# Two mixed sequence layers, a modulated attention block and product-key experts

A Trainium2 kernel in Tile, and a series of changes to it. Each change is traced through the code, then its result is given.

The kernel keeps the residual `XT` in SBUF with features on partitions, and runs `layer` twice, then the block in `second`, then the expert stage in `peer`. Most weights are loaded through tag `w`, split into a high and a low part by `wsplit`, and multiplied by three matmuls per product into PSUM tiles of tags such as `acc`; ScalarE and VectorE evacuate the results. `second` is a generator, and hooks inside layer 1 issue its first four segments between that layer's stages, while `modulation` returns `prep` and six parts that fill eight columns of `modt` each. Data dependencies follow the order in which the code issues reads and writes, and `at` only sets a scheduling priority. A tile's slot returns to its tag after every access to the tile is done, and most tags of pool `b1` have one slot.

## The inputs

The reference program's inputs, by name, type and shape:

~~~text
x: float32 [1, 256, 1024]
positions: int32 [1, 256]
norm_g: float32 [2, 1024]
w_in: float32 [2, 1024, 4376]
b_gate: float32 [2, 24]
cmp_pos: float32 [2, 2, 32, 64]
cmp_w1: float32 [2, 2, 2048, 256]
cmp_w2: float32 [2, 2, 256, 64]
lru_conv_w: float32 [2, 4, 512]
lru_conv_b: float32 [2, 512]
lru_w_a: float32 [2, 8, 64, 64]
lru_b_a: float32 [2, 512]
lru_w_i: float32 [2, 8, 64, 64]
lru_b_i: float32 [2, 512]
lru_lam: float32 [2, 512]
conv_dw_w: float32 [2, 31, 512]
conv_dw_b: float32 [2, 512]
conv_ln_g: float32 [2, 512]
conv_ln_b: float32 [2, 512]
conv_w_pw2: float32 [2, 512, 512]
w_out: float32 [2, 1536, 1024]
final_g: float32 [1024]
c_2: float32 [1, 1024]
ctx_2: float32 [1, 256, 1024]
c_ctx_2: float32 [1024]
w_ada_2: float32 [1, 1024, 6144]
b_ada_2: float32 [1, 6144]
g_norm1_2: float32 [1, 1024]
w_in_2: float32 [1, 1024, 2000]
g_cq_2: float32 [1, 256]
w_uq_2: float32 [1, 256, 768]
g_ckv_2: float32 [1, 128]
w_ukv_2: float32 [1, 128, 1024]
g_qn_2: float32 [1, 192]
g_kn_2: float32 [1, 192]
conv_qk_2: float32 [1, 3, 512]
b_igate_2: float32 [1, 2, 4]
b_fgate_2: float32 [1, 2, 4]
g_mlstm_2: float32 [1, 512]
w_out_2: float32 [1, 1024, 1024]
g_norm2_2: float32 [1, 1024]
w_pq_2: float32 [1, 1024, 2048]
sub_keys_2: float32 [1, 8, 2, 128, 128]
expert_u_2: float32 [1, 16384, 1024]
expert_v_2: float32 [1, 16384, 1024]
~~~

## The kernel

This version passes the check below. Parts that the changes do not touch are left out, as marked.

~~~python
import numpy as np
import concourse.bacc as bacc
import concourse.bass as bass
import concourse.tile as tile
from concourse import mybir
from concourse.bass_utils import run_bass_kernel_spmd
F32 = mybir.dt.float32
F32R = mybir.dt.float32r
BF = mybir.dt.bfloat16
F16 = mybir.dt.float16
I32 = mybir.dt.int32
U32 = mybir.dt.uint32
AF = mybir.ActivationFunctionType
ALU = mybir.AluOpType
AX = mybir.AxisListType
PSUM = bass.MemoryType.PSUM
T = 256
D = 1024
EPS = 1e-6
NEG = -1e30
MAGIC = 1597463007.0
QC, KCC, VCC, KSC, VSC, KWC, VWC, GC, ZNC, UC, ZLC, GAC, GBC, ZCC = (
# ... lines 23 to 31 left out
_o = 0
for _n, _w in (("fg", 8), ("g1", 8), ("g2", 8), ("gcq", 2), ("gckv", 1), ("gqn", 1), ("gqr", 1),
               ("gkn", 1), ("gkr", 1), ("cqk", 12), ("bada", 48), ("c", 16)):
    PB2[_n] = (_o, _o + _w)
    _o += _w
NPB2 = _o
CN = {}
# ... lines 39 to 44 left out
NCN = _o
def _ktile(w, n):
    k, m = w.shape
    return w.reshape(k // 128, 128, m // n, n).transpose(2, 1, 0, 3)
def _pk(w):
    return w.reshape(w.shape[0] // 128, 128, w.shape[1]).transpose(1, 0, 2)
def _vec(v):
    return v.reshape(-1, 128).T
def constants():
    c = np.zeros((128, NCN), np.float32)
    def put(name, v):
        a, b = CN[name]
        c[:, a:b] = v
# ... lines 58 to 62 left out
    def perm(blk):
        m = np.zeros((128, 128))
        half = blk // 2
        for b in range(0, 128, blk):
            for i in range(half):
                m[b + half + i, b + i] = -1.0
                m[b + i, b + half + i] = 1.0
        return m
# ... lines 71 to 95 left out
HP = [g * 4 + j for j in range(4) for g in range(2)]
def pack(inp):
# ... lines 98 to 122 left out
    wo = f["w_out"][:, rows]
    o["woa"] = np.stack([_ktile(wo[l][:1024], 128) for l in range(2)])
    o["wob"] = np.stack([_ktile(wo[l][1024:], 256) for l in range(2)])
    o["pw2"] = np.stack([_pk(f["conv_w_pw2"][l]) for l in range(2)])
    o["cw1"] = np.stack([np.stack([_pk(f["cmp_w1"][l, a]) for a in range(2)]) for l in range(2)])
    w2 = np.stack([np.stack([_pk(f["cmp_w2"][l, a]) for a in range(2)]) for l in range(2)])
# ... lines 129 to 136 left out
    def put(l, name, v):
        a, b = PB1[name]
        pb[l, :, a:b] = v
# ... lines 140 to 153 left out
    def put2(name, v):
        a, b = PB2[name]
        pb2[:, a:b] = v
    put2("fg", _vec(f["final_g"]))
    put2("g1", _vec(f["g_norm1_2"][0]))
    put2("g2", _vec(f["g_norm2_2"][0]))
# ... lines 160 to 164 left out
        put2(nm + "r", np.concatenate([g[128:], g[128:]])[:, None])
    put2("cqk", f["conv_qk_2"][0].T.reshape(4, 128, 3).transpose(1, 0, 2).reshape(128, 12))
    put2("bada", _vec(f["b_ada_2"][0]))
    put2("c", np.stack([_vec(f["c_2"][0]), _vec(f["c_ctx_2"])], axis=-1).reshape(128, 16))
    o["pb2"] = pb2
    wi = f["w_in_2"][0]
    kr = 384 + ar(64)
    gc2 = 1984 + ar(16)
    t2 = [ar(128), 128 + ar(128), 256 + ar(128)] + [448 + i * 128 + ar(128) for i in range(4)]
    w2 = np.zeros((8, 128, 8, 128), np.float32)
    w2[:7] = _ktile(wi[:, np.concatenate(t2)], 128)
    w2[7, :, :, 0:80] = _pk(wi[:, np.concatenate([kr, gc2])])
    o["w2t"] = w2
    o["w2v"] = _pk(wi[:, 960:1472])
    o["w2o"] = _pk(wi[:, 1472:1984])
    o["bif"] = np.concatenate([f["b_igate_2"][0].reshape(-1), f["b_fgate_2"][0].reshape(-1)])[None]
    o["gml"] = f["g_mlstm_2"]
    uq = f["w_uq_2"][0]
    uc = [h * 192 + ar(128) for h in range(4)]
    uc += [np.concatenate([h * 192 + 128 + ar(64) for h in (2 * r, 2 * r + 1)]) for r in range(2)]
    o["wuq"] = _pk(uq[:, np.concatenate(uc)])
    ukv = f["w_ukv_2"][0]
    kc = [h * 256 + ar(128) for h in range(4)] + [h * 256 + 128 + ar(128) for h in range(4)]
    o["wukv"] = ukv[:, np.concatenate(kc)]
    o["wo2"] = _ktile(f["w_out_2"][0], 128)
    o["wada"] = f["w_ada_2"][0].reshape(8, 128, 6, 4, 256).transpose(2, 0, 1, 3, 4)
    o["wpq"] = _ktile(f["w_pq_2"][0], 128)
    o["subk"] = f["sub_keys_2"][0].reshape(16, 128, 128).transpose(2, 0, 1)
    u = f["expert_u_2"][0]
    o["eu"] = u.reshape(128, 128, 8, 128).transpose(0, 3, 2, 1)
    o["ev"] = f["expert_v_2"][0].reshape(128, 128, 1024)
    return {k: np.ascontiguousarray(v) for k, v in o.items()}
P = dict(glu=10, kv=31, kk=36, q=41, cmp=46, cmpd=5, w1n=52, cv0=35, cvd=35, att=65, attd=5,
         mix=130, woa=135, ln=145, pw2=160, wob=165, mod=5, m1=5, m2=120, sp=25, L0=10, L1=200, S=380, B=500, cx=125, h1=2, h2=6, X=12, rt=2, g0=-20, ga=80, gb=150, gc=130)
def program(tc, A, dbg=lambda *a: None, stop=99):
    nc = tc.nc
    act, dve, pe, pool = nc.scalar, nc.vector, nc.tensor, nc.gpsimd
    cnt = [0]
    def at(us):
        tc.cur_priority = 1000 + int(us * 1000)
    def mk(p, shape, dt=F32, tag=None, bufs=None):
        cnt[0] += 1
        kw = {} if bufs is None else {"bufs": bufs}
        return p.tile(list(shape), dt, name=f"{tag}_{cnt[0]}", tag=tag, **kw)
    def mm(out, lhsT, rhs, start, stop):
        pe.matmul(out, lhsT, rhs, start=start, stop=stop)
    def tr(out, in_, ident):
        pe.transpose(out, in_, ident)
    def stt(out, a, s, b, op0, op1, e=None):
        (e or dve).scalar_tensor_tensor(out, a, s, b, op0=op0, op1=op1)
    def ts(out, a, s1, s2, op0, op1=ALU.bypass, e=None):
        (e or dve).tensor_scalar(out, a, s1, s2, op0=op0, op1=op1)
    def tt(out, a, b, op, e=None):
        (e or dve).tensor_tensor(out, a, b, op=op)
    mul, add, sub = ALU.mult, ALU.add, ALU.subtract
    at(0)
    cp = tc.alloc_tile_pool(name="cp", bufs=1)
    wp = tc.alloc_tile_pool(name="wp", bufs=1)
    XT = mk(cp, [128, 8, T], tag="XT")
    for k in range(0, 8, 2):
        nc.sync.dma_start(XT[:, k:k + 2], A["xT"][:, k:k + 2])
    cst = mk(cp, [128, NCN], tag="cst")
    nc.sync.dma_start(cst[:, 0:256], A["const"][:, 0:256])
    def C(name):
        a, b = CN[name]
        return cst[:, a:b]
    ident, ones = C("ident"), C("ones")
# ... lines 232 to 237 left out
    def P1(l, name):
        a, b = PB1[name]
        return pb1[l][:, a:b]
    def P2(name):
        a, b = PB2[name]
        return pb2[:, a:b]
# ... lines 244 to 247 left out
    LOAD_LEAD, SPLIT_LEAD = 25000, 6000
    NRAW, NSP, NWA, NWM = 5, 3, 2, 2
    def wload(src, shape, tag="w", bufs=NRAW, pl=wp):
        p = tc.cur_priority
        tc.cur_priority = max(p - LOAD_LEAD, 2000)
        w = mk(pl, shape, tag=tag, bufs=bufs)
        nc.sync.dma_start(w, src)
        tc.cur_priority = p
        return w
    def wsplit(src, shape, tag="w"):
        w = wload(src, shape, tag)
        p = tc.cur_priority
        tc.cur_priority = max(p - SPLIT_LEAD, 0)
        hi = mk(wp, shape, F32R, tag=tag + "h", bufs=NSP)
        act.activation(hi, w, AF.Copy)
        lo = mk(wp, shape, F32R, tag=tag + "l", bufs=NSP)
        tt(lo, w, hi.bitcast(F32), sub)
        tc.cur_priority = p
        return hi, lo
    def mm3(out, pairs, first=True, last=True):
        n = len(pairs)
        for i, (ah, al, bh, bl) in enumerate(pairs):
            mm(out, ah, bh, first and i == 0, False)
            mm(out, ah, bl, False, False)
            mm(out, al, bh, False, last and i == n - 1)
    def rsqrt(p, v, shape, tag, bufs=2):
        y = mk(p, shape, I32, tag=tag + "y", bufs=bufs)
        ts(y, v.bitcast(I32), -0.5, MAGIC, mul, add)
        y = y.bitcast(F32)
        hv = mk(p, shape, tag=tag + "h", bufs=bufs)
        ts(hv, v, -0.5, None, mul)
        t = mk(p, shape, tag=tag + "t", bufs=bufs)
        for _ in range(3):
            tt(t, y, y, mul)
            tt(t, t, hv, mul)
            stt(y, t, 1.5, y, add, mul)
        return y
    ps = tc.alloc_tile_pool(name="ps", bufs=2, space=PSUM)
    PB = dict(acc=3, s=2, t=2, c=1)
    def psum(tag, shape):
        return mk(ps, shape, tag=tag, bufs=PB[tag])
    def total(p, srcs, square, scales=None):
# ... lines 290 to 307 left out
        return r[0:32 * c], 32 * c
    def token_sums(p, srcs, scales=None):
        r, c = total(p, srcs, True, scales)
        acc = psum("s", [128, 2])
        for b in range(2):
            mm(acc[:, b:b + 1], r[:, b * 128:b * 128 + 128], ones[0:c, 0:1], True, True)
        return acc
    def spread(p, y):
        bc = psum("t", [128, T])
        for b in range(2):
            dg = mk(p, [128, 128], tag="dg", bufs=2)
            ts(dg, ident, y[:, b:b + 1], None, mul)
            mm(bc[:, b * 128:b * 128 + 128], ones, dg, True, True)
        return bc
    def norm_rstd(p, srcs, dim, eps=EPS):
        acc = token_sums(p, srcs)
        v = mk(p, [128, 2], tag="nv", bufs=2)
        ts(v, acc, 1.0 / (32 * dim), eps, mul, add)
        return spread(p, rsqrt(p, v, [128, 2], "n"))
    hh = mk(cp, [128, 8, T], F32R, tag="hh")
    hl = mk(cp, [128, 8, T], F32R, tag="hl")
    def norm_apply(p, src, gain, shift=None, hi=hh, lo=hl, bc=None):
        if bc is None:
            bc = norm_rstd(p, [src[:, k] for k in range(8)], D)
        for k in range(0, 8, 2):
            t = mk(p, [128, 2, T], tag="tmp2", bufs=2)
            for q in range(2):
                stt(t[:, q], src[:, k + q], gain[:, k + q:k + q + 1], bc, mul, mul)
            if shift is None:
                act.activation(hi[:, k:k + 2], t, AF.Copy)
                tt(lo[:, k:k + 2], t, hi[:, k:k + 2].bitcast(F32), sub)
            else:
                for q in range(k, k + 2):
                    act.activation(hi[:, q], t[:, q - k], AF.Identity, bias=shift[:, q:q + 1])
                    stt(lo[:, q], t[:, q - k], shift[:, q:q + 1], hi[:, q].bitcast(F32), add, sub)
    b1 = tc.alloc_tile_pool(name="b1", bufs=1)
    lo64, hi64, full = slice(0, 64), slice(64, 128), slice(0, 128)
    def slot(tag, n, dt=F32, bufs=1):
        return mk(b1, [128, SLOTS[tag]], dt, tag=tag, bufs=bufs)[:, 0:n]
    SLOTS = dict(g1=2048, g2=2048, g3=2048, g4=2048, g5=2048, g6=2048, gz4=1024, cz=1024, lu=2180, cs=512, silc=258,
# ... lines 348 to 371 left out
    def tables():
# ... lines 373 to 378 left out
        BIG = 12582912.0
        HALFPI = 1.5707963267948966
        PI_IN = 3.1415925
# ... lines 382 to 416 left out
    def layer(l, L, hook=lambda n: None):
        at(L)
        norm_apply(b1, XT, P1(l, "ng"))
        if l == 0:
            at(L + P["sp"])
            small_params()
            tables()
        def proj2(i, t=None):
            acc = psum("acc", [128, 2, T])
            for q in range(2):
                if t is not None:
                    at(L + t + 2.6 * q)
                wh, wl = wsplit(A["w1"][l, i + q], [128, 8, 128])
                mm3(acc[:, q], [(wh[:, k], wl[:, k], hh[:, k], hl[:, k]) for k in range(8)])
            if t is not None:
                at(L + t + 5.2)
            return acc
        def rope(acc, n, outs):
            u = mk(b1, [128, 2, T], tag="tmp2", bufs=2)
            act.activation(u[:, 0:n], acc[:, 0:n], AF.Copy)
            rot = psum("s", [128, 2, T])
            mm(rot[:, 0:n], C("perm1"), u[:, 0:n], True, True)
            t2 = mk(b1, [128, 2, T], tag="tmp2b", bufs=2)
            tt(t2[:, 0:n], rot[:, 0:n], sinT[:, None, :].broadcast_to([128, n, T]), mul)
            tt(u[:, 0:n], u[:, 0:n], cosT[:, None, :].broadcast_to([128, n, T]), mul)
            for dst, sl in outs:
                tt(dst, u[sl, 0:n], t2[sl, 0:n], add)
        for i in (0, 2):
            gb = proj2(2 * i, P["glu"] + 5.2 * i)
            th = mk(b1, [128, 2, T], tag="tmp2", bufs=2)
            act.activation(th, gb, AF.Tanh, scale=0.5)
            ga = proj2(2 * i + 2, P["glu"] + 5.2 + 5.2 * i)
            stt(uc[:, i:i + 2, 30:], th, 1.0, ga, add, mul)
        g5 = slot("g5", 2048).rearrange("p (w n) -> p w n", w=2)
        cv = g5[:, 0].rearrange("p (i t) -> p i t", i=4)
# ... lines 452 to 515 left out
        for i, (k0, k1) in enumerate(((0, 3), (3, 6), (6, 8))):
            at(L + P["w1n"] + 3.7 * i)
            wnh, wnl = wsplit(A["w1n"][l, :, k0:k1], [128, k1 - k0, 280])
            for b in range(2):
                bs = slice(b * 128, b * 128 + 128)
                mm3(nacc[b], [(hh[:, k, bs], hl[:, k, bs], wnh[:, k - k0], wnl[:, k - k0]) for k in range(k0, k1)],
                    k0 == 0, k1 == 8)
        bgb = mk(b1, [128, 24], tag="bgb", bufs=2)
# ... lines 524 to 543 left out
        def lru_in(i):
            u = proj2(8 + i)
            act.activation(ul[:, i:i + 2, 3:], u, AF.Copy)
        def lru_gates(i):
            act.activation(xc[:, i], ul[:, i, 0:T], AF.Identity, scale=lcw[:, i * 4:i * 4 + 1], bias=lcb[:, i:i + 1])
            for j in range(1, 4):
                stt(xc[:, i], ul[:, i, j:j + T], lcw[:, i * 4 + j:i * 4 + j + 1], xc[:, i], mul, add)
            rp = psum("s", [128, 2, T])
            for w in range(2):
                mm(rp[:, w], wai[:, w, i], xc[:, i], True, True)
            act.activation(tha[:, i], rp[:, 0], AF.Tanh, scale=0.5, bias=hba[l][:, i:i + 1])
            act.activation(thi[:, i], rp[:, 1], AF.Tanh, scale=0.5, bias=hbi[l][:, i:i + 1])
# ... lines 556 to 572 left out
        def zpair(i):
            acc = proj2(20 + i)
            th = mk(b1, [128, 2, T], tag="tmp2", bufs=2)
            act.activation(th, acc, AF.Tanh, scale=0.5)
            stt(gz[:, i:i + 2] if i < 8 else gzc[:, i - 8:i - 6], th, 1.0, acc, add, mul)
        onat = []
        def attend(b):
# ... lines 580 to 586 left out
            for bi in (1, 2):
                ops = psum("t", [128, 512])
                step = 2 - b
                for jj in range(0, 4, step):
# ... lines 591 to 595 left out
                    nh = 2 * step
                    s2 = sps.rearrange("p a g k -> p (a g) k")
                    mx = mk(b1, [128, 4], tag="mxs", bufs=4)
                    dve.tensor_reduce(mx[:, 0:nh], s2, axis=AX.X, op=ALU.max)
                    ts(mx[:, 0:nh], mx[:, 0:nh], -0.125, None, mul)
                    pr = mk(b1, [128, nh, nk], tag="pr", bufs=3)
                    for i in range(nh):
                        act.activation(pr[:, i], s2[:, i], AF.Exp, bias=mx[:, i:i + 1], scale=0.125,
                                       accum_out=sums[:, bi, 2 * jj + i:2 * jj + i + 1])
                    yield
# ... lines 606 to 654 left out
            tt(o8, o8, ow, add)
        other = [lambda: lru_in(0), lambda: lru_in(2), lambda: lru_gates(0), lambda: zpair(4), lambda: lru_gates(1),
                 lambda: zpair(6), lambda: lru_gates(2), lambda: zpair(8), lambda: lru_gates(3), lambda: zpair(10),
                 lru_scan, lambda: zpair(0), lambda: zpair(2)]
        n = 0
        for b in range(2):
            for _ in attend(b):
                at(L + P["att"] + P["attd"] * n)
                if n > 0 and other:
                    other.pop(0)()
                n += 1
        for f in other:
            f()
        g6 = slot("g6", 2048, F32R).rearrange("p (w i t) -> p w i t", w=2, i=4)
        mch, mcl = g6[:, 0], g6[:, 1]
        def pick(i):
            return (hh, hl, i) if i < 8 else (mch, mcl, i - 8)
        def msplit(i, src):
            h, lo, j = pick(i)
            act.activation(h[:, j:j + 2], src, AF.Copy)
            tt(lo[:, j:j + 2], src, h[:, j:j + 2].bitcast(F32), sub)
        at(L + P["mix"])
        for i in (0, 2):
            tt(gz[:, 4 + i:6 + i], xc[:, i:i + 2], gz[:, 4 + i:6 + i], mul)
            msplit(4 + i, gz[:, 4 + i:6 + i])
        for b in range(2):
            bs = slice(b * 128, b * 128 + 128)
            yps = psum("t", [128, 4, 128])
            for j in range(4):
                tr(yps[:, j], onat[b][:, j * 128:(j + 1) * 128], ident)
            tt(gz[:, 0:4, bs], yps, gz[:, 0:4, bs], mul)
        for i in (0, 2):
            msplit(i, gz[:, i:i + 2])
        hook(0)
        for n in range(0, 8, 2):
            if n == P["h1"]:
                hook(1)
            if n == P["h2"]:
                hook(2)
            acc = psum("acc", [128, 2, T])
            for q in range(2):
                at(L + P["woa"] + 2.6 * (n + q))
                wh, wl = wsplit(A["woa"][l, n + q], [128, 8, 128])
                mm3(acc[:, q], [(wh[:, k], wl[:, k], hh[:, k], hl[:, k]) for k in (4, 5, 6, 7, 0, 1, 2, 3)])
            stt(XT[:, n:n + 2], acc, 0.5, XT[:, n:n + 2], mul, add)
        at(L + P["ln"])
        r, _ = total(b1, [cv[:, k] for k in range(4)], False)
        mu = psum("s", [128, T])
        mm(mu, ones, r, True, True)
        for i in range(4):
            stt(cv[:, i], mu, -1.0 / (32 * 512), cv[:, i], mul, add)
        bc = norm_rstd(b1, [cv[:, k] for k in range(4)], 512, 4 * EPS)
        pw = [wload(A["pw2"][l, :, k:k + 2], [128, 2, 512], "wa", NWA, b1) for k in (0, 2)]
        for i in range(4):
            stt(cv[:, i], cv[:, i], P1(l, "lng")[:, i:i + 1], bc, mul, mul)
            th = mk(b1, [128, T], tag="tmp", bufs=3)
            act.activation(th, cv[:, i], AF.Tanh, scale=0.5, bias=hlb[l][:, i:i + 1])
            ts(cv[:, i], cv[:, i], P1(l, "lnb")[:, i:i + 1], None, add)
            stt(cv[:, i], th, 1.0, cv[:, i], add, mul)
        hook(3)
        at(L + P["pw2"])
        for n in (0, 2):
            acc = psum("acc", [128, 2, T])
            for q in range(2):
                for k in range(4):
                    mm(acc[:, q], pw[k // 2][:, k % 2, (n + q) * 128:(n + q + 1) * 128], cv[:, k], k == 0, k == 3)
            stt(gzc[:, n:n + 2], acc, 0.5, gzc[:, n:n + 2], mul, mul)
            msplit(8 + n, gzc[:, n:n + 2])
        for n2 in range(4):
            at(L + P["wob"] + 2.6 * n2)
            wh, wl = wsplit(A["wob"][l, n2], [128, 4, 256])
            acc = psum("acc", [128, 2, T])
            for q in range(2):
                s = slice(q * 128, q * 128 + 128)
                mm3(acc[:, q], [(wh[:, k, s], wl[:, k, s], mch[:, k], mcl[:, k]) for k in range(4)])
            stt(XT[:, n2 * 2:n2 * 2 + 2], acc, 0.5, XT[:, n2 * 2:n2 * 2 + 2], mul, add)
    modt = mk(cp, [128, 48, 2], tag="modt")
    mg = {}
    def modulation():
        sc = slot("silc", 256).rearrange("p (k w) -> p k w", k=8)
        def prep():
            nc.sync.dma_start(pb2, A["pb2"])
            cT = P2("c").rearrange("p (k w) -> p k w", w=2)
            pool.memset(sc, 0.0)
            s2 = sc[:, :, 0:2]
            act.activation(s2, cT, AF.Tanh, scale=0.5)
            stt(s2, s2, 1.0, cT, add, mul)
            ts(s2, s2, 0.5, None, mul)
        def part(m):
            acc = psum("c", [128, 256])
            for k in range(8):
                w = wload(A["wada"][m, k], [128, 4, 256], "wm", NWM, b1)
                for j in range(4):
                    pe.matmul(acc[32 * j:32 * j + 32], sc[:, k], w[:, j], start=k == 0, stop=k == 7,
                              tile_position=(0, 32 * j))
            rows = slot("rows", 256)
            act.activation(rows, acc, AF.Copy)
            tp = psum("c", [128, 2, 128])
            for q in range(2):
                tr(tp[:, q], rows[:, q * 128:q * 128 + 128], ident)
            src = tp.rearrange("p q (j w) -> p j q w", w=32)[:, :, :, 0:2]
            tt(modt[:, m * 8:m * 8 + 8].rearrange("p (j q) w -> p j q w", q=2), src,
               P2("bada")[:, m * 8:m * 8 + 8].rearrange("p (j q) -> p j q", q=2)[:, :, :, None].broadcast_to([128, 4, 2, 2]), add)
            for nm, m_, w, g in (("lat", 1, 0, "g1"), ("ctx", 1, 1, "g1"), ("pr", 4, 0, "g2")):
                if m == m_:
                    g_ = mk(cp, [128, 8], tag="mg" + nm)
                    stt(g_, modt[:, m * 8:m * 8 + 8, w], 1.0, P2(g), add, mul)
                    mg[nm] = g_
        return [prep] + [lambda m=m: part(m) for m in (1, 0, 2, 4, 3, 5)]
    def second(C0, S):
        dbg("modt", modt)
        at(C0 - 15)
        CX = slot("g1", 2048).rearrange("p (k t) -> p k t", k=8)
        nc.sync.dma_start(CX, A["ctxT"])
        chh = slot("g2", 2048, F32R).rearrange("p (k t) -> p k t", k=8)
        chl = slot("g3", 2048, F32R).rearrange("p (k t) -> p k t", k=8)
        H = [(chh, chl), (hh, hl)]
        at(C0)
        norm_apply(b1, CX, mg["ctx"], modt[:, 0:8, 1], hi=chh, lo=chl)
        maskp = []
        for d, nm in ((0, "rmask"), (1, "cmask")):
            t = mk(b1, [128, 128], BF, tag=f"mkp{d}")
            ts(t, C(nm), -1.0, None, mul)
            maskp.append(t)
        bif = mk(b1, [128, 16], tag="bif")
        nc.sync.dma_start(bif, A["bif"].broadcast_to([128, 16]))
        def proj(w, tiles, t):
            acc = psum("acc", [128, 2, T])
            h, lo = H[w]
            for q, i in enumerate(tiles):
                at(t + 2.6 * q)
                wh, wl = wsplit(A["w2t"][i], [128, 8, 128])
                mm3(acc[:, q], [(wh[:, k], wl[:, k], h[:, k], lo[:, k]) for k in range(8)])
            at(t + 2.6 * len(tiles))
            return acc
        def natural(name, w, t):
            accs = [psum("acc", [128, 512]) for _ in range(2)]
            h, lo = H[w]
            for i, k0 in enumerate(range(0, 8, 2)):
                at(t + 2.6 * i)
                wh, wl = wsplit(A[name][:, k0:k0 + 2], [128, 2, 512])
                for b in range(2):
                    bs = slice(b * 128, b * 128 + 128)
                    mm3(accs[b], [(h[:, k, bs], lo[:, k, bs], wh[:, k - k0], wl[:, k - k0]) for k in (k0, k0 + 1)],
                        k0 == 0, k0 == 6)
            return accs
        GT = mk(b1, [128, 4, 16], tag="GT")
        va = slot("lu", 2080).rearrange("p (q h v) -> p q h v", q=4, h=4)
        pool.memset(va[:, :, :, 128:129], 1.0)
        km = slot("cz", 1024).rearrange("p (r w t) -> p r w t", r=2, w=2)
        qz = slot("gz4", 1024).rearrange("p (r e t) -> p r e t", r=2, e=2)
        pool.memset(qz, 0.0)
        ckv = slot("pr", 512, bufs=3).rearrange("p (w t) -> p w t", w=2)
        krr = slot("pr", 512, bufs=3).rearrange("p (w t) -> p w t", w=2)
        skr = slot("pr", 512, bufs=3).rearrange("p (w t) -> p w t", w=2)
        cq = slot("tmp2b", 512, bufs=2).rearrange("p (w t) -> p w t", w=2)
        cqk = P2("cqk")
        cu = [slot(t, T + 2) for t in ("silc", "rows", "ang")]
        for c_ in cu:
# ... lines 814 to 816 left out
        def conv3(acc, i, outs):
            u = cu[ci[0] % 3]
            ci[0] += 1
            act.activation(u[:, 1:T + 1], acc, AF.Copy)
            y = mk(b1, [128, T], tag="tmp", bufs=3)
            act.activation(y, u[:, 0:T], AF.Copy, scale=cqk[:, 3 * i:3 * i + 1])
            for j in (1, 2):
                stt(y, u[:, j:j + T], cqk[:, 3 * i + j:3 * i + j + 1], y, mul, add)
            th = mk(b1, [128, T], tag="tmp", bufs=3)
            act.activation(th, y, AF.Tanh, scale=0.5)
            for dst, sl in outs:
                stt(dst, th[sl], 1.0, y[sl], add, mul)
        def gates(w, acc):
            gt = slot("hidr", T)[0:16]
            act.copy(gt, acc[64:80])
            gp = psum("t", [128, 2, 16])
            for b in range(2):
                tr(gp[:, b], gt[:, b * 128:b * 128 + 128], ident[0:16, 0:16])
            tt(GT[:, 2 * w:2 * w + 2], gp, bif[:, None, :].broadcast_to([128, 2, 16]), add)
        def kvr(w, t):
            acc = proj(w, (2, 7), t)
            act.activation(ckv[:, w], acc[:, 0], AF.Copy)
            gates(w, acc[:, 1])
            act.activation(skr[0:64, w], acc[0:64, 1], AF.Square)
            for sl in (lo64, hi64):
                act.activation(krr[sl, w], acc[0:64, 1], AF.Copy, scale=P2("gkr")[lo64])
        def keys(w, t):
            acc = proj(w, (5, 6), t)
            for r in range(2):
                conv3(acc[:, r], 2 + r, [(km[:, r, w], full)])
        def values(w, t):
            for b, acc in enumerate(natural("w2v", w, t)):
                act.activation(va[:, w * 2 + b, :, 0:128], acc.rearrange("p (h v) -> p h v", v=128), AF.Copy)
        yield
        kvr(0, C0 + 15)
        yield
        keys(0, C0 + 21)
        yield
        values(0, C0 + 27)
        yield
        at(S)
        xs = [XT[:, k] for k in range(8)]
        fg = P2("fg")
        s1, s2 = token_sums(b1, xs), token_sums(b1, xs, fg)
        v1 = mk(b1, [128, 2], tag="nv", bufs=2)
        ts(v1, s1, 1.0 / (32 * D), EPS, mul, add)
        s2s = mk(b1, [128, 2], tag="s2s")
        ts(s2s, s2, 1.0 / (32 * D), None, mul)
        y1 = rsqrt(b1, v1, [128, 2], "n")
        v2 = mk(b1, [128, 2], tag="nv", bufs=2)
        tt(v2, y1, y1, mul)
        tt(v2, v2, s2s, mul)
        ts(v2, v2, EPS, None, add)
        y2 = rsqrt(b1, v2, [128, 2], "n")
        tt(y2, y1, y2, mul)
        fgl = mk(b1, [128, 8], tag="fgl")
        tt(fgl, fg, mg["lat"], mul)
        norm_apply(b1, XT, fgl, modt[:, 0:8, 0], bc=spread(b1, y2))
        at(S + 20)
        bc = spread(b1, y1)
        for k in range(8):
            stt(XT[:, k], XT[:, k], fg[:, k:k + 1], bc, mul, mul)
        dbg("x1", XT)
        X = S + P["X"]
        accq = proj(1, (0, 1), X)
        act.activation(cq, accq, AF.Copy)
        kvr(1, X + 5)
        def rope2(u, dst):
            rot = psum("s", [128, T])
            mm(rot, C("perm2"), u, True, True)
            t1 = mk(b1, [128, T], tag="tmp", bufs=3)
            tt(t1, u, C("cos2"), mul)
            t2 = mk(b1, [128, T], tag="tmp", bufs=3)
            tt(t2, rot, C("sin2"), mul)
            tt(dst, t1, t2, add)
# ... lines 892 to 903 left out
        def tiles(v, ix, dl):
            return v[:, ix[0]:ix[-1] + 1:(ix[1] - ix[0] if len(ix) > 1 else 1), dl]
# ... lines 906 to 937 left out
        for w in range(2):
            bc = norm_rstd(b1, [ckv[:, w]], 128)
            stt(ckv[:, w], ckv[:, w], P2("gckv"), bc, mul, mul)
        bc = norm_rstd(b1, [cq[:, k] for k in range(2)], 256)
        for i in range(2):
            stt(cq[:, i], cq[:, i], P2("gcq")[:, i:i + 1], bc, mul, mul)
        wkv = wload(A["wukv"], [128, 1024])
        wuq = [wload(A["wuq"][:, k], [128, 768]) for k in range(2)]
# ... lines 946 to 950 left out
        for h in range(4):
# ... lines 952 to 954 left out
            act.activation(sq, acc, AF.Square)
            act.activation(kn[:, h], acc, AF.Copy, scale=P2("gkn"))
            for q in range(4):
                qs = slice(q * 128, q * 128 + 128)
# ... lines 959 to 968 left out
        u = mk(b1, [128, 2, T], tag="tmp2", bufs=2)
        act.activation(u, accr, AF.Copy, scale=P2("gqr"))
        for r in range(2):
            rope2(u[:, r], qr[:, r])
        ssq = psum("t", [128, 2, 4])
        for h in range(0, 4, 2):
# ... lines 975 to 979 left out
            act.activation(sq, acc, AF.Square)
            act.activation(qn[:, h:h + 2], acc, AF.Copy, scale=P2("gqn"))
            for q in range(2):
                for b in range(2):
# ... lines 984 to 990 left out
        v = mk(b1, [128, 24], tag="ssv")
        ts(v[:, 0:16], ssk.rearrange("p h q -> p (h q)"), 1.0 / 192, EPS, mul, add)
        ts(v[:, 16:24], ssq.rearrange("p b h -> p (b h)"), 1.0 / 192, EPS, mul, add)
        rk = rsqrt(b1, v, [128, 24], "rk", 1)
        rq = mk(b1, [128, 8], tag="rq")
        ts(rq, rk[:, 16:24], 192.0 ** -0.5, None, mul)
# ... lines 997 to 999 left out
        for h in range(4):
            bc = psum("s", [128, 512])
            for q in range(4):
                dg = mk(b1, [128, 128], tag="dg", bufs=2)
                ts(dg, ident, rk[:, h * 4 + q:h * 4 + q + 1], None, mul)
                mm(bc[:, q * 128:(q + 1) * 128], ones, dg, True, True)
            tt(kn[:, h], kn[:, h], bc, mul)
            hs = (lo64, hi64)[h % 2]
            tt(krz[hs, h], krf[hs], bc[hs], mul)
        accq = proj(1, (3, 4), X + 10)
        for r in range(2):
# ... lines 1011 to 1022 left out
        for h in range(4):
# ... lines 1024 to 1043 left out
            for kt in range(4):
                mm(o, vml[:, kt, h * 128:(h + 1) * 128], pTs[:, kt], kt == 0, kt == 3)
            act.activation(chh[:, h], o, AF.Copy)
            tt(chl[:, h], o, chh[:, h].bitcast(F32), sub)
        hs = [slot(t, 512).rearrange("p (h v) -> p h v", h=4) for t in ("vsw", "kv")]
        for r in range(2):
# ... lines 1050 to 1055 left out
            for d in range(2):
                W = []
                for e in range(2):
# ... lines 1059 to 1066 left out
                    E = slot("wm", 1024, bufs=NWM).rearrange("p (q t c) -> p q t c", q=4, t=2)
# ... lines 1068 to 1097 left out
        for b in range(2):
            bs = slice(b * 128, b * 128 + 128)
            ss = mk(b1, [128, 4], tag=f"ss{b}")
            for h in range(4):
                junk = mk(b1, [128, 128], tag="dg", bufs=2)
                act.activation(junk, hs[b][:, h], AF.Square, accum_out=ss[:, h:h + 1])
            ts(ss, ss, 1.0 / 128, EPS, mul, add)
            y = rsqrt(b1, ss, [128, 4], f"rl{b}", 1)
            ts(y, y, 0.5, None, mul)
            tt(hs[b], hs[b], y[:, :, None].broadcast_to([128, 4, 128]), mul)
# ... lines 1108 to 1110 left out
            for h in range(4):
                tr(tp[:, h], hs[b][:, h], ident)
            act.activation(chh[:, 4:8, bs], tp, AF.Copy)
            tt(chl[:, 4:8, bs], tp, chh[:, 4:8, bs].bitcast(F32), sub)
        dbg("mix", chh.bitcast(F32))
        gt1 = modt[:, 16:24, 0]
        for n in range(8):
            at(X + 95 + 2.6 * n)
            wh, wl = wsplit(A["wo2"][n], [128, 8, 128])
            acc = psum("acc", [128, T])
            mm3(acc, [(wh[:, k], wl[:, k], chh[:, k], chl[:, k]) for k in range(8)])
            stt(XT[:, n], acc, gt1[:, n:n + 1], XT[:, n], mul, add)
        dbg("x2", XT)
        at(X + 117)
        norm_apply(b1, XT, mg["pr"], modt[:, 24:32, 0])
        dbg("h2h", hh.bitcast(F32))
        b1.release()
    def peer(B):
        pp = tc.alloc_tile_pool(name="pp", bufs=1, reuse_waits="tile")
        ab = tc.alloc_tile_pool(name="ab", bufs=3, reuse_waits="tile")
        pq = tc.alloc_tile_pool(name="pq", bufs=2, space=PSUM, reuse_waits="tile")
        QB = dict(u=2, v=4, g=2)
        def pst(tag, shape):
            return mk(pq, shape, tag=tag, bufs=QB[tag])
# ... lines 1135 to 1141 left out
        def top16(v, ix, src, n):
            dve.max(v[:, 0:8], src)
            dve.max_index(ix[:, 0:8], v[:, 0:8], src)
            w = mk(pp, [128, n], tag="tmp", bufs=2)
            dve.match_replace(w, v[:, 0:8], src, -3e38)
            dve.max(v[:, 8:16], w)
            dve.max_index(ix[:, 8:16], v[:, 8:16], w)
        for q4 in range(4):
            sp = [pst("g", [128, 4, 128]) for b in range(2)]
            for i2 in range(0, 4, 2):
                acc = pst("u", [128, 2, T])
                for q in range(2):
                    hp = q4 * 4 + i2 + q
                    at(B + 2.6 * hp)
                    wh, wl = wsplit(A["wpq"][hp], [128, 8, 128])
                    mm3(acc[:, q], [(wh[:, k], wl[:, k], hh[:, k], hl[:, k]) for k in range(8)])
                qs = mk(pp, [128, 2, T], tag="ah", bufs=2)
                act.activation(qs, acc, AF.Copy)
                for q in range(2):
                    hp = q4 * 4 + i2 + q
                    for b in range(2):
                        mm(sp[b][:, i2 + q], qs[:, q, b * 128:b * 128 + 128], sk[:, hp], True, True)
            at(B + 10.4 * q4 + 12)
            for b in range(2):
                for ii in range(4):
                    hp = q4 * 4 + ii
                    top16(sv[b][:, hp], si[b][:, hp], sp[b][:, ii], 128)
        at(B + 60)
        xn = XT.rearrange("p k t -> p (k t)").rearrange("p (b d) -> p b d", b=2)
        xp = [pst("v", [128, 4, 128]) for _ in range(4)]
        for b in range(2):
            for k in range(8):
                tr(xp[b * 2 + k // 4][:, k % 4], XT[:, k, b * 128:b * 128 + 128], ident)
        for i in range(4):
            act.activation(xn[:, i // 2, (i % 2) * 512:(i % 2) * 512 + 512],
                           xp[i].rearrange("p a b -> p (a b)"), AF.Copy)
        AT = {}
        def phase_u(i, t):
            if i % 32 == 0:
                AT[i // 32] = mk(ab, [128, 32, T], tag="A", bufs=3)
            acc = pst("u", [128, 2, T])
            for q in range(2):
                at(t + 2.6 * q)
                wh, wl = wsplit(A["eu"][i + q], [128, 8, 128])
                mm3(acc[:, q], [(wh[:, k], wl[:, k], hh[:, k], hl[:, k]) for k in range(8)])
            act.activation(AT[i // 32][:, i % 32:i % 32 + 2], acc, AF.Gelu)
        idx = {n: mk(pp, [128, T], F16, tag="ix" + n) for n in ("i", "j", "gh", "gl")}
# ... lines 1189 to 1242 left out
        def gmul(m0, nm, t, dt):
            i0, w = m0 * 32, nm * 32
            for t0 in range(0, T, 8):
                at(t + dt * t0 / T)
                tk = slice(t0, t0 + 8)
                def bc(n, w):
                    return idx[n][:, None, tk].broadcast_to([128, w, 8])
                J = mk(pp, [128, 128, 8], F16, tag="cand", bufs=2)
                tt(J, iox, bc("j", 128), ALU.is_equal)
                I = mk(pp, [128, w, 8], F16, tag="I", bufs=1)
                tt(I, iox[:, i0:i0 + w], bc("i", w), ALU.is_equal)
                ig = mk(pp, [128, 2, w, 8], F16, tag="oh", bufs=2)
                tt(ig[:, 0], I, bc("gh", w), mul)
                tt(ig[:, 1], I, bc("gl", w), mul)
                gp = pst("g", [128, w, 8])
                for q in range(8):
# ... lines 1259 to 1264 left out
        def phase_v(i, t):
# ... lines 1266 to 1273 left out
            for q in range(2):
                at(t + 2.6 * q)
                vh, vl = wsplit(A["ev"][i + q], [128, 1024])
                st, sp = i + q == 0, i + q == 127
                for b in range(2):
                    bs = slice(b * 128, b * 128 + 128)
# ... lines 1280 to 1283 left out
                    for d in range(2):
                        ds = slice(d * 512, d * 512 + 512)
                        mm(vacc[b * 2 + d], al[:, q, bs], vh[:, ds], False, sp)
        U = B + 43
        t = U
        routing(U + P["rt"])
        for i in range(0, 96, 2):
            phase_u(i, t)
            t += 5.2
            if i == 62:
                gmul(0, 2, t + P["g0"], P["ga"])
        gmul(2, 1, t + 2, P["gb"])
        for i in range(0, 32, 2):
            phase_v(i, t)
            t += 5.2
        for i in range(96, 128, 2):
            phase_u(i, t)
            t += 5.2
        gmul(3, 1, t + 2, P["gc"])
        for i in range(32, 128, 2):
            phase_v(i, t)
            t += 5.2
        fin = mk(ab, [128, 6, 512], tag="A", bufs=3)
        gtb = fin[:, 4:6]
        for hf in range(2):
            gp = pst("g", [128, 512])
            for k in range(4):
                gc = mk(pp, [128, 128], tag="gc", bufs=1)
                dve.tensor_copy(gc, modt[:, 40 + hf * 4 + k, 0:1].broadcast_to([128, 128]))
                mm(gp[:, k * 128:k * 128 + 128], gc, ident, True, True)
            act.activation(gtb[:, hf], gp, AF.Copy)
        for b in range(2):
            for d in range(2):
                o = fin[:, b * 2 + d]
                tt(o, vacc[b * 2 + d], gtb[:, d], mul)
                tt(o, o, xn[:, b, d * 512:d * 512 + 512], add)
                nc.sync.dma_start(A["out"][b * 128:b * 128 + 128, d * 512:d * 512 + 512], o)
        pq.release()
        ab.release()
        pp.release()
    steps = modulation()
    at(P["mod"])
    for f in steps[0:3]:
        f()
    layer(0, P["L0"])
    at(P["L1"] + P["m1"])
    for f in steps[3:5]:
        f()
    two = second(P["L1"] + P["cx"], P["S"])
    def hook(n):
        if n == 0:
            at(P["L1"] + P["m2"])
            for f in steps[5:7]:
                f()
        next(two)
    layer(1, P["L1"], hook)
    for _ in two:
        pass
    ps.release()
    peer(P["B"])
    wp.release()
    cp.release()
def kernel(**inputs):
    packed = pack(inputs)
    nc = bacc.Bacc("TRN2", target_bir_lowering=False, num_devices=1)
    A = {k: nc.dram_tensor(k, v.shape, mybir.dt.from_np(v.dtype), kind="ExternalInput").ap() for k, v in packed.items()}
    A["out"] = nc.dram_tensor("out", (T, D), F32, kind="ExternalOutput").ap()
    with tile.TileContext(nc, schedule_with_timeline_sim=True) as tc:
        program(tc, A)
    r = run_bass_kernel_spmd(nc, [packed], core_ids=[0])
    return np.asarray(r.results[0]["out"]).reshape(1, T, D)
~~~

## The check

Each version is built for the chip and then run in the instruction-level simulator with its race detector on. The run must end, and the outputs must be finite and agree with the reference within bounds. A version can fail by a data race (a PSUM bank conflict among them), a semaphore race, a deadlock, NaN or inf, wrong values, a read of memory that it has not written, or a refusal by the build. The simulator fills memory that was never written with NaN and refuses most reads of bytes that still belong to an earlier tile. Tile gives a tile its slot at its first write; tiles of one tag take their slots in the order in which the code first writes them, while other ready work may be reordered; a deadlock over slots is found when the kernel is built.

## Change 1, to the kernel above

~~~diff
--- before.py
+++ after.py
@@ -195,7 +195,7 @@
     o["ev"] = f["expert_v_2"][0].reshape(128, 128, 1024)
     return {k: np.ascontiguousarray(v) for k, v in o.items()}
 P = dict(glu=10, kv=31, kk=36, q=41, cmp=46, cmpd=5, w1n=52, cv0=35, cvd=35, att=65, attd=5,
-         mix=130, woa=135, ln=145, pw2=160, wob=165, mod=5, m1=5, m2=120, sp=25, L0=10, L1=200, S=380, B=500, cx=125, h1=2, h2=6, X=12, rt=2, g0=-20, ga=80, gb=150, gc=130)
+         mix=130, woa=135, ln=145, pw2=160, wob=165, mod=5, m1=5, m2=5, sp=25, L0=10, L1=200, S=380, B=500, cx=125, h1=2, h2=6, X=12, rt=2, g0=-20, ga=80, gb=150, gc=130)
 def program(tc, A, dbg=lambda *a: None, stop=99):
     nc = tc.nc
     act, dve, pe, pool = nc.scalar, nc.vector, nc.tensor, nc.gpsimd
@@ -1330,13 +1330,10 @@
     for f in steps[3:5]:
         f()
     two = second(P["L1"] + P["cx"], P["S"])
-    def hook(n):
-        if n == 0:
-            at(P["L1"] + P["m2"])
-            for f in steps[5:7]:
-                f()
-        next(two)
-    layer(1, P["L1"], hook)
+    layer(1, P["L1"], lambda n: next(two))
+    at(P["S"] + P["m2"])
+    for f in steps[5:7]:
+        f()
     for _ in two:
         pass
     ps.release()
~~~

The change moves `steps[5:7]`, the modulation parts for `m` 3 and 5, from the first hook of layer 1 to after that layer, and lowers `m2` to 5. Two things are to be checked: whether `modt[:, 24:32]` and `modt[:, 40:48]` are written before their readers, and whether the tiles of tags `silc` and `rows`, among them `sc`, `cu[0]` and `cu[1]`, can each be released before the next needs its slot.

`part(m)` writes `modt[:, m * 8:m * 8 + 8]`, so `m` 3 fills columns 24:32 and `m` 5 fills 40:48. The moved loop stands before `for _ in two:`, whose last segment reads `modt[:, 24:32, 0]`, and before `peer`, which reads from column 40. Code order is right there.

Tags `silc` and `rows` have one slot each. `sc` holds `silc` until the matmuls of `m` 5 have read it, and these now stand after layer 1. The first hook already makes `cu`, and `for c_ in cu:` must fill the edge columns 0 and 257, which `conv3` reads but never writes. So `cu[0]` waits for `sc`.

The matmuls of `m` 5 need the single `c` bank after `tp` of `m` 3, and `tp` needs that part's `rows` tile. `rows` is held by `cu[1]`, first in code order, until `conv3` has read it. `conv3` takes `cu` in turn, with its `y` tiles of tag `tmp` written in code order, so `cu[1]` waits behind `cu[0]`. The circle is closed.

Verdict: it deadlocks.

Result: the version deadlocked.

~~~text
DeadlockException: Deadlock detected!
Tile silc_773_4636 (needed by I-4639, InstMemset from kernel.py::814) is waiting for a slot of tag 'silc' of pool 'b1' (bufs=1); all of that tag's slots are held by silc_19_102.
Tile g5_1035_6030 (needed by I-6031, InstMemset from kernel.py::998) is waiting for a slot of tag 'g5' of pool 'b1' (bufs=1); all of that tag's slots are held by g5_496_3023.
Tile wm_891_5413 (needed by I-5414, InstDMACopy from kernel.py::254) is waiting for a slot of tag 'wm' of pool 'b1' (bufs=2); all of that tag's slots are held by wm_889_5401, wm_890_5407.
Tile gz4_768_4630 (needed by I-4631, InstMemset from kernel.py::806) is waiting for a slot of tag 'gz4' of pool 'b1' (bufs=1); all of that tag's slots are held by gz4_579_3610.
[cut]
~~~

## Change 2, to the kernel above

~~~diff
--- before.py
+++ after.py
@@ -685,12 +685,7 @@
             tt(gz[:, 0:4, bs], yps, gz[:, 0:4, bs], mul)
         for i in (0, 2):
             msplit(i, gz[:, i:i + 2])
-        hook(0)
         for n in range(0, 8, 2):
-            if n == P["h1"]:
-                hook(1)
-            if n == P["h2"]:
-                hook(2)
             acc = psum("acc", [128, 2, T])
             for q in range(2):
                 at(L + P["woa"] + 2.6 * (n + q))
@@ -769,8 +764,33 @@
         chh = slot("g2", 2048, F32R).rearrange("p (k t) -> p k t", k=8)
         chl = slot("g3", 2048, F32R).rearrange("p (k t) -> p k t", k=8)
         H = [(chh, chl), (hh, hl)]
-        at(C0)
+        at(S + 1)
         norm_apply(b1, CX, mg["ctx"], modt[:, 0:8, 1], hi=chh, lo=chl)
+        at(S)
+        xs = [XT[:, k] for k in range(8)]
+        fg = P2("fg")
+        s1, s2 = token_sums(b1, xs), token_sums(b1, xs, fg)
+        v1 = mk(b1, [128, 2], tag="nv", bufs=2)
+        ts(v1, s1, 1.0 / (32 * D), EPS, mul, add)
+        s2s = mk(b1, [128, 2], tag="s2s")
+        ts(s2s, s2, 1.0 / (32 * D), None, mul)
+        y1 = rsqrt(b1, v1, [128, 2], "n")
+        v2 = mk(b1, [128, 2], tag="nv", bufs=2)
+        tt(v2, y1, y1, mul)
+        tt(v2, v2, s2s, mul)
+        ts(v2, v2, EPS, None, add)
+        y2 = rsqrt(b1, v2, [128, 2], "n")
+        tt(y2, y1, y2, mul)
+        fgl = mk(b1, [128, 8], tag="fgl")
+        tt(fgl, fg, mg["lat"], mul)
+        norm_apply(b1, XT, fgl, modt[:, 0:8, 0], bc=spread(b1, y2))
+        at(S + 20)
+        bc = spread(b1, y1)
+        for k in range(8):
+            stt(XT[:, k], XT[:, k], fg[:, k:k + 1], bc, mul, mul)
+        dbg("x1", XT)
+        dbg("hctx", chh.bitcast(F32))
+        dbg("hlat", hh.bitcast(F32))
         maskp = []
         for d, nm in ((0, "rmask"), (1, "cmask")):
             t = mk(b1, [128, 128], BF, tag=f"mkp{d}")
~~~

The change leaves `hook(3)` as the only hook call in `layer`, and adds a copy of the `XT` normalization block before the first `yield` of `second`. Two things are to be checked: whether `XT` is normalized exactly once, after the last `wob` addition of layer 1, and whether `steps[5:7]` run before `modt[:, 24:32, 0]` and the `modt` columns from 40 are read.

With one hook call left, the first `next(two)` comes from `hook(3)`, after the `woa` loop and before `at(L + P["pw2"])`. The copied block scales `XT` by `fg` and `y1` there. The four passes of the `wob` loop then add to this scaled `XT`, and the original block under `at(S)` scales it again. `XT` is normalized twice, once too early, which makes the values wrong.

`program` runs `steps[5:7]` only under `if n == 0:`, and `layer` now passes only 3. The parts that run are `m` 1, 0, 2 and 4, which fill `modt` columns 8:16, 0:8, 16:24 and 32:40. Columns 24:32 and 40:48 have no writer.

`norm_apply(b1, XT, mg["pr"], modt[:, 24:32, 0])` passes column 24 as the `bias` of its first `act.activation`. That read of unwritten memory comes before `peer`, so before any output is stored, and it is met before wrong values can be compared. A chip would add leftover bytes.

Verdict: it reads memory that it has not written, or goes out of bounds.

Result: the version read memory that it had not written, or went out of bounds.

~~~text
RuntimeError: Attempt to read data for sbuf tensor modt_18_101 (id: 23) accessed memory that's uninitialized
~~~

## Change 3, to the kernel above

~~~diff
--- before.py
+++ after.py
@@ -769,8 +769,33 @@
         chh = slot("g2", 2048, F32R).rearrange("p (k t) -> p k t", k=8)
         chl = slot("g3", 2048, F32R).rearrange("p (k t) -> p k t", k=8)
         H = [(chh, chl), (hh, hl)]
-        at(C0)
+        at(S + 1)
         norm_apply(b1, CX, mg["ctx"], modt[:, 0:8, 1], hi=chh, lo=chl)
+        at(S)
+        xs = [XT[:, k] for k in range(8)]
+        fg = P2("fg")
+        s1, s2 = token_sums(b1, xs), token_sums(b1, xs, fg)
+        v1 = mk(b1, [128, 2], tag="nv", bufs=2)
+        ts(v1, s1, 1.0 / (32 * D), EPS, mul, add)
+        s2s = mk(b1, [128, 2], tag="s2s")
+        ts(s2s, s2, 1.0 / (32 * D), None, mul)
+        y1 = rsqrt(b1, v1, [128, 2], "n")
+        v2 = mk(b1, [128, 2], tag="nv", bufs=2)
+        tt(v2, y1, y1, mul)
+        tt(v2, v2, s2s, mul)
+        ts(v2, v2, EPS, None, add)
+        y2 = rsqrt(b1, v2, [128, 2], "n")
+        tt(y2, y1, y2, mul)
+        fgl = mk(b1, [128, 8], tag="fgl")
+        tt(fgl, fg, mg["lat"], mul)
+        norm_apply(b1, XT, fgl, modt[:, 0:8, 0], bc=spread(b1, y2))
+        at(S + 20)
+        bc = spread(b1, y1)
+        for k in range(8):
+            stt(XT[:, k], XT[:, k], fg[:, k:k + 1], bc, mul, mul)
+        dbg("x1", XT)
+        dbg("hctx", chh.bitcast(F32))
+        dbg("hlat", hh.bitcast(F32))
         maskp = []
         for d, nm in ((0, "rmask"), (1, "cmask")):
             t = mk(b1, [128, 128], BF, tag=f"mkp{d}")
~~~

The change adds a copy of the `XT` normalization block, with its writes of `hh`, `hl` and `XT`, before the first `yield` of `second`. Two things are to be checked: whether `hh` and `hl` hold the `msplit` results until the `woa` matmuls of layer 1 have read them, and whether `XT` is normalized exactly once, after the `woa` and `wob` additions.

The `msplit` calls for `i` 0, 2, 4 and 6 fill all eight planes of `hh` and `hl` with the mixed values, and `hook(0)` follows directly. It runs `second` up to its first `yield`, which now contains `norm_apply(b1, XT, fgl, modt[:, 0:8, 0], bc=spread(b1, y2))`. No `hi` or `lo` is given, so the defaults `hh` and `hl` apply and all eight planes are overwritten. The `woa` matmuls, issued after the hook, read `hh[:, k]` and `hl[:, k]` for `k` 0 to 7. They are ordered after the later writer, so they multiply the `woa` weights by the normalized `XT`, and the mixed values are lost.

In the same segment `XT[:, k]` is scaled by `fg` and `bc` before the four `woa` and four `wob` updates add to it. The block under `at(S)` is still there and scales `XT` a second time. Every column involved is written and finite, so nothing stops the run. Both faults reach `out`, which no longer matches the reference.

Verdict: it gives wrong values.

Result: the version gave wrong values.

~~~text
output 0 (1, 256, 1024): relative error 1.225e+00 (under 2e-2 is asked for); farthest at (0, 163, 434): 94.28459167480469 for -46.011085510253906
~~~

## Change 4, to the kernel above

~~~diff
--- before.py
+++ after.py
@@ -711,7 +711,6 @@
             act.activation(th, cv[:, i], AF.Tanh, scale=0.5, bias=hlb[l][:, i:i + 1])
             ts(cv[:, i], cv[:, i], P1(l, "lnb")[:, i:i + 1], None, add)
             stt(cv[:, i], th, 1.0, cv[:, i], add, mul)
-        hook(3)
         at(L + P["pw2"])
         for n in (0, 2):
             acc = psum("acc", [128, 2, T])
~~~

The change removes `hook(3)` from `layer`, so the `values(0, C0 + 27)` segment of `second` is issued by the closing `for _ in two` loop, after layer 1. Two things are to be checked: whether `values(0, ...)` fills its part of `va` from `chh` and `chl` before `va` is read, and whether its `w` and `acc` tiles can take their slots after those of the `pw2` and `wob` stages.

`hook(0)`, `hook(1)` and `hook(2)` still issue the setup, `kvr(0, C0 + 15)` and `keys(0, C0 + 21)`. The first step of `for _ in two:` then issues `values(0, C0 + 27)` and stops at the following `yield`. It reads `H[0]`, which is `chh` and `chl`, filled by the setup. The `pw2` and `wob` stages, now ahead of it, write `gzc`, `mch`, `mcl` and `XT`, none of these. `chh` is next written by `act.activation(chh[:, h], o, AF.Copy)`, after that last `yield`. `values` writes `va[:, 0]` and `va[:, 1]`, and everything that consumes `va` belongs to the final segment, which is issued later.

`natural` makes four `w` tiles over five slots, with `wh` and `wl` over three each, and every step's split frees its `w` tile, and its matmuls free the other two. It holds two `acc` tiles of three banks until the copies into `va`. The `wob` tiles come first in each tag. Besides the weights, their matmuls read only `mch` and `mcl`, and their `acc` is freed by the `stt` into `XT`. Nothing there waits for `values`, so the slots return.

Verdict: it passes the check.

Result: the version passed the check.
